# A change to a kernel

A Trainium2 kernel in Tile. Each change is traced through the code before it is run; then its result is given, and at the end why.

## The inputs

From the reference program:

~~~python
D_MODEL = 2048
BATCH = 1
SEQ = 256
DEPTH = 1
HEAD_DIM = 128
N_Q_HEADS = D_MODEL // HEAD_DIM
N_KV_HEADS = N_Q_HEADS // 4
Q_PER_KV = N_Q_HEADS // N_KV_HEADS
ATTN_WIDTH = N_Q_HEADS * HEAD_DIM
KV_WIDTH = N_KV_HEADS * HEAD_DIM
AXIS_ROPE_DIM = HEAD_DIM // 2
ROPE_THETA = 10000.0
Q_BLOCK = 128
FOURIER_GROUPS = 8
FOURIER_GROUP_DIM = 128
FOURIER_WIDTH = FOURIER_GROUPS * FOURIER_GROUP_DIM
N_BRANCHES = 2
IN_WIDTH = ATTN_WIDTH + 2 * KV_WIDTH + FOURIER_WIDTH + N_BRANCHES * D_MODEL
SPLIT_POINTS = [ATTN_WIDTH, ATTN_WIDTH + KV_WIDTH, ATTN_WIDTH + 2 * KV_WIDTH,
                ATTN_WIDTH + 2 * KV_WIDTH + FOURIER_WIDTH]
D_FF = ((8 * D_MODEL // 3 + 255) // 256) * 256
MACARON_WEIGHT = 0.5
GRID_W = 64
EPS = 1e-6
kernel_name = "hybrid_gated_fnet_axial_gqa_macaron"
_drawn_inputs = setup_inputs
def setup_inputs(seed: int = 0) -> dict:
    key = jax.random.key(seed)
    ks = jax.random.split(key, 21)
    def w(k, shape, fan_in):
        return jax.random.normal(k, shape, jnp.float32) * (fan_in ** -0.5)
    def gain(k, shape):
        return 1.0 + 0.05 * jax.random.normal(k, shape, jnp.float32)
    L = DEPTH
    return {
        "x": jax.random.normal(ks[0], (BATCH, SEQ, D_MODEL), jnp.float32),
        "ffn1_pre_g": gain(ks[1], (L, D_MODEL)),
        "ffn1_w_gate": w(ks[2], (L, D_MODEL, D_FF), D_MODEL),
        "ffn1_w_up": w(ks[3], (L, D_MODEL, D_FF), D_MODEL),
        "ffn1_w_down": w(ks[4], (L, D_FF, D_MODEL), D_FF),
        "ffn1_post_g": gain(ks[5], (L, D_MODEL)),
        "mix_pre_g": gain(ks[6], (L, D_MODEL)),
        "w_in": w(ks[7], (L, D_MODEL, IN_WIDTH), D_MODEL),
        "b_gate": 0.1 * jax.random.normal(ks[8], (L, N_BRANCHES, D_MODEL), jnp.float32),
        "q_norm_g": gain(ks[9], (L, HEAD_DIM)),
        "k_norm_g": gain(ks[10], (L, HEAD_DIM)),
        "w_attn_o": w(ks[11], (L, ATTN_WIDTH, D_MODEL), ATTN_WIDTH),
        "w_fourier": w(ks[12], (L, FOURIER_WIDTH, D_MODEL), FOURIER_WIDTH),
        "w_out": w(ks[13], (L, D_MODEL, D_MODEL), D_MODEL),
        "mix_post_g": gain(ks[14], (L, D_MODEL)),
        "ffn2_pre_g": gain(ks[15], (L, D_MODEL)),
        "ffn2_w_gate": w(ks[16], (L, D_MODEL, D_FF), D_MODEL),
        "ffn2_w_up": w(ks[17], (L, D_MODEL, D_FF), D_MODEL),
        "ffn2_w_down": w(ks[18], (L, D_FF, D_MODEL), D_FF),
        "ffn2_post_g": gain(ks[19], (L, D_MODEL)),
    }
def setup_inputs(seed=0):
    import zlib
    import numpy as np
    out = dict(_drawn_inputs(seed))
    spreads = {}
    factors = {'q_norm_g': 8.0, 'k_norm_g': 8.0, 'ffn2_post_g': 3.685}
    for name, (base, spread) in spreads.items():
        noise = np.random.default_rng([zlib.crc32(name.encode()), seed]).standard_normal(out[name].shape)
        drawn = base * np.exp(spread * noise) if base else spread * noise
        out[name] = __import__('jax').numpy.asarray(drawn.astype(out[name].dtype))
    for name, factor in factors.items():
        out[name] = (out[name] * factor).astype(out[name].dtype)
    return out
~~~

## The kernel

This version passes the check below. Parts that the changes do not touch are left out, as marked.

~~~python
import math
from contextlib import ExitStack
import numpy as np
import concourse.bass as bass
import concourse.tile as tile
from concourse import mybir
from concourse._compat import with_exitstack
F32 = mybir.dt.float32
F32R = mybir.dt.float32r
BF16 = mybir.dt.bfloat16
I32 = mybir.dt.int32
AF = mybir.ActivationFunctionType
ALU = mybir.AluOpType
AX = mybir.AxisListType
P = 128
D = 2048
S = 256
NT = S // P
KD = D // P
F = 5632
NB = 512
CK = 4
CW = CK * NB
HD = 128
NH = 16
NKV = 4
GROUPS = 8
GH = GROUPS // 2
HW = 64
OW = GH * (HW - 1)
PO = 2 * (HW - 1)
NS = 2 * GH
EW = OW + NS
NYR = 72
EPS = 1e-6
QSCALE = HD ** -0.5
WP = 2
RAW_BUFS = 5
RING = 6
RING_B8 = 2
RAW_B8 = (0, 2, 4, 6)
SPARE = (None, None, "chunk", "u")
SPARE_NEXT = ("b8", None, None, None)
B8 = 12
PLAIN = 2
BY_SEVEN = (0, 1, 2, 4, 5, 6)
CH = 3
WARM = 8
F_AHEAD = 4
BY_POOL = ()
@with_exitstack
def encoder_layer(
    ctx: ExitStack,
    tc: tile.TileContext,
    x, xgT,
    f1_gate, f1_up, f1_gu, f1_down, f1_post,
    mix_pre, w_in, w_f, b_gate, q_g, k_g, w_ao, w_fo, w_fn, w_out, mix_post,
    f2_pre, f2_gate, f2_up, f2_gu, f2_down, f2_post,
    rope_cos, rope_sin, dft_pos, dft_ch, dft_ones, dft_mid, ident_in,
    out,
):
    nc = tc.nc
    pool = lambda name, bufs, **k: ctx.enter_context(tc.tile_pool(name=name, bufs=bufs, **k))
    const = pool("const", 1)
    wraw = pool("wraw", RAW_BUFS)
    wring = pool("wring", RING)
    b8 = pool("b8", B8)
    chunk = pool("chunk", CH)
    wk = pool("wk", 8)
    xpool = pool("xpool", 3)
    sm = pool("sm", 8)
    pmm = pool("pmm", 5, space=bass.MemoryType.PSUM)
    ptr = pool("ptr", 3, space=bass.MemoryType.PSUM)
    V, A, T = nc.vector, nc.scalar, nc.tensor
    def load(dst, src):
        nc.sync.dma_start(dst, src)
    def big(name, dt=F32, shape=None):
        return b8.tile(shape or [P, D], dt, tag="b8", name=name)
    def work(name, shape=None):
        return wk.tile(shape or [P, NB], F32, tag="wk", name=name)
    def workr(name, shape=None):
        return wk.tile(shape or [P, NB], F32R, tag="wk", name=name)
    def small(name, n):
        if n < 4:
            return sm.tile([P, n], F32, tag="sm" + str(n), name=name)
        return sm.tile([P, 5], F32, tag="sm5", name=name)[:, 0:n]
    latest = {}
    def split(hi, lo, src):
        a = A.activation(hi, src, AF.Copy)
        v = V.tensor_tensor(out=lo, in0=src, in1=hi.bitcast(F32), op=ALU.subtract)
        latest["A"], latest["V"] = a.ins, v.ins
    def mm3(ps, lh, ll, rh, rl, first, last, onto=False):
        T.matmul(ps, lh, rh, start=first, stop=False, skip_group_check=onto)
        T.matmul(ps, lh, rl, start=False, stop=False, skip_group_check=onto)
        return T.matmul(ps, ll, rh, start=False, stop=last, skip_group_check=onto)
    ident = const.tile([P, P], F32, name="ident")
    def piece(src, k0, n, pools=None):
        shape, part = [P, WP, NB], slice(0, n)
        raw = wraw.tile(shape, F32, tag="raw", name="raw")[:, part, :]
        load(raw, src.rearrange("p (k c) -> p k c", k=CK)[:, k0:k0 + n, :])
        pl, th, tl = pools or (wring, "hi", "lo")
        hi = pl.tile(shape, F32R, tag=th, name="whi")[:, part, :]
        lo = pl.tile(shape, F32R, tag=tl, name="wlo")[:, part, :]
        split(hi, lo, raw)
        return [(hi[:, k, :], lo[:, k, :]) for k in range(n)]
    def pieces(src, spare=None):
        whole = {}
        def part(k0):
            if spare in (None, "chunk"):
                return piece(src, k0, WP, (chunk, "ch_hi", "ch_lo") if spare else None)
            if not whole:
                for c in ("h", "l"):
                    shape = [P, CK, NB]
                    whole[c] = big("w" + c, F32R, shape)
            raw = wraw.tile([P, WP, NB], F32, tag="raw", name="raw")
            load(raw[:], src.rearrange("p (k c) -> p k c", k=CK)[:, k0:k0 + WP, :])
            hi, lo = (whole[c][:, k0:k0 + WP, :] for c in "hl")
            split(hi, lo, raw[:])
            return [(hi[:, j, :], lo[:, j, :]) for j in range(WP)]
        return [lambda k0=k0: part(k0) for k0 in range(0, CK, WP)]
    def weights(src, spare=None):
        return [t for load_part in pieces(src, spare) for t in load_part()]
    def rsqrt_steps(ssq, n, inv, name, mult=1.0, pre=None):
        up = (8.0 / 3.0 / mult) ** 2
        a, y, t, w, q, z, t2, w2, r = (small(name + c, n) for c in "aytwqzuvr")
        i = sm.tile([P, n], I32, tag="smi" + str(n), name=name + "i")
        if pre is None:
            yield r, V.tensor_scalar(out=a[:], in0=ssq, scalar1=inv * up, scalar2=EPS * up, op0=ALU.mult, op1=ALU.add)
        else:
            yield r, V.scalar_tensor_tensor(out=a[:], in0=ssq, scalar=inv * up, in1=pre, op0=ALU.mult, op1=ALU.add)
        yield r, V.tensor_scalar(out=i[:], in0=a[:].bitcast(I32), scalar1=1, scalar2=None, op0=ALU.logical_shift_right)
        yield r, V.tensor_scalar(out=y[:].bitcast(I32), in0=i[:], scalar1=-1.0, scalar2=float(0x5F3759DF),
                                 op0=ALU.mult, op1=ALU.add)
        yield r, V.tensor_tensor(out=t[:], in0=y[:], in1=y[:], op=ALU.mult)
        yield r, V.tensor_tensor(out=w[:], in0=t[:], in1=a[:], op=ALU.mult)
        yield r, V.scalar_tensor_tensor(out=q[:], in0=w[:], scalar=-10.0 / 3.0, in1=w[:], op0=ALU.add, op1=ALU.mult)
        yield r, V.scalar_tensor_tensor(out=z[:], in0=q[:], scalar=5.0, in1=y[:], op0=ALU.add, op1=ALU.mult)
        yield r, V.tensor_tensor(out=t2[:], in0=z[:], in1=z[:], op=ALU.mult)
        yield r, V.scalar_tensor_tensor(out=w2[:], in0=t2[:], scalar=-0.5 * 9.0 / 64.0, in1=a[:],
                                        op0=ALU.mult, op1=ALU.mult)
        yield r, V.scalar_tensor_tensor(out=r[:], in0=w2[:], scalar=1.5, in1=z[:], op0=ALU.add, op1=ALU.mult)
    def rsqrt(*args, **kw):
        for r, _ in rsqrt_steps(*args, **kw):
            pass
        return r
    def transpose4(src, hi_dst, lo_dst):
        pt = ptr.tile([P, 4, P], F32, tag="tr", name="pt")
        for j in range(4):
            T.transpose(pt[:, j, :], src[:, j * P:(j + 1) * P], ident[:])
        split(hi_dst, lo_dst, pt[:])
    def new_chunk(name):
        return (chunk.tile([P, 4, S], F32R, tag="ch_hi", name=name + "h"),
                chunk.tile([P, 4, S], F32R, tag="ch_lo", name=name + "l"))
    def new_u(t):
        return tuple(big(f"u{c}{t}", F32R, [P, KD, P]) for c in "hl")
    def col_block(u, w, nb, between=(), at=()):
        at = list(at)
        ps = [pmm.tile([P, NB], F32, tag="mm", name="pc") for _ in range(NT)]
        step = KD / (len(between) + 1)
        done = 0
        for kg in range(KD // CK):
            wt = weights(w[nb, kg])
            for k in range(CK):
                kk = kg * CK + k
                while at and kk >= at[0][0]:
                    with tc.issue_after(mm.ins):
                        at.pop(0)[1]()
                if done < len(between) and kk >= (done + 1) * step:
                    if between[done]:
                        with tc.issue_after(mm.ins):
                            between[done]()
                    done += 1
# ... lines 173 to 175 left out
    def row_part(ch, wt, t, cb, y, first=False, part=slice(0, NB), onto=False):
        ps = pmm.tile([P, NB], F32, tag="mm", name="pr")[:, part]
        ts = slice(t * P, (t + 1) * P)
        dst = cbs(y[t], cb)[:, part]
        if onto:
            A.activation(ps, dst, AF.Copy)
        for k in range(CK):
            mm = mm3(ps, ch[0][:, k, ts], ch[1][:, k, ts], *(w[:, part] for w in wt[k]), not onto and k == 0, k == CK - 1, onto)
        if onto:
            return mm, ps
        if first:
            A.activation(dst, ps, AF.Copy)
        else:
            V.tensor_tensor(out=dst, in0=ps, in1=dst, op=ALU.add)
        return mm
    def row_block(ch, w, rb, y, first, between=(), inside={}):
        for cb in range(D // NB):
            wt = weights(w[rb, cb])
            if cb < len(between) and between[cb]:
                with tc.issue_after(mm.ins):
                    between[cb]()
            for t in range(NT):
                if (cb, t) in inside:
                    with tc.issue_after(mm.ins):
                        inside[cb, t]()
                mm = row_part(ch, wt, t, cb, y, first)
    def row_blocks(chs, w, rb, y, between=()):
        for cb in range(D // NB):
            if cb < len(between) and between[cb]:
                with tc.issue_after(mm.ins):
                    between[cb]()
            ps = [pmm.tile([P, NB], F32, tag="mm", name="pr") for _ in range(NT)]
            for i, ch in enumerate(chs):
                wt = weights(w[rb + i, cb])
                for t in range(NT):
                    ts = slice(t * P, (t + 1) * P)
                    for k in range(CK):
                        mm = mm3(ps[t][:], ch[0][:, k, ts], ch[1][:, k, ts], *wt[k],
                                 i == 0 and k == 0, i == len(chs) - 1 and k == CK - 1)
            for t in range(NT):
                A.activation(cbs(y[t], cb), ps[t][:], AF.Copy)
    def last_rows(ch, w, rb, y, norm, nxt=None, w_next=None):
        ws = [weights(w[rb, cb], spare=SPARE[cb]) for cb in range(D // NB)]
        def row(t, cb):
            mm, ps = row_part(ch, ws[cb], t, cb, y, onto=True)
            norm.block(t, cb, ps)
            return mm
        if nxt is None:
            for t in range(NT):
                for i, (lo, n) in enumerate(norm.parts):
                    cb, part = lo // NB, slice(lo % NB, lo % NB + n)
                    _, ps = row_part(ch, ws[cb], t, cb, y, part=part, onto=True)
                    norm.block(t, i, ps)
                norm.sums(t)
                norm.scale(t)
                for i in range(len(norm.parts)):
                    norm.add(t, i)
            return None
        parts = [pieces(w_next[kg], SPARE_NEXT[kg]) for kg in range(KD // CK)]
        wn = [part() for part in parts[0]]
        for cb in range(D // NB):
            row(0, cb)
        norm.sums(0)
        def give(t, *bs):
            for b in bs:
                norm.add(t, b)
            for b in bs:
                nxt.times(t, b)
        def turn_behind(mm, t, *bs):
            with tc.issue_after(mm.ins):
                for b in bs:
                    nxt.turn(t, b)
        ps = [pmm.tile([P, NB], F32, tag="mm", name="pc") for _ in range(NT)]
        def col(t, kg):
            for k in range(kg * CK, kg * CK + CK):
                hi, lo = wn[k // WP][k % WP]
                mm = mm3(ps[t][:], nxt.u[t][0][:, k, :], nxt.u[t][1][:, k, :], hi, lo, k == 0, k == KD - 1)
            return mm
        def more(kg, i):
            wn.append(parts[kg][i]())
        with tc.manual_schedule(engines={mybir.EngineType.DVE}):
            more(1, 0)
            norm.scale(0)
            row(1, 0)
            give(0, 0)
# ... lines 261 to 265 left out
            mm = row(1, 3)
            more(1, 1)
            turn_behind(mm, 0, 1, 2)
            mm = col(0, 0)
            more(2, 0)
            norm.sums(1)
            nxt.squares(0)
            def in_chain():
                yield
                more(2, 1)
                yield
                yield
                turn_behind(mm, 0, 3)
            norm.scale(1, beside=in_chain())
            col(0, 1)
            more(3, 0)
            give(1, 0)
            more(3, 1)
            mm = col(0, 2)
            turn_behind(mm, 1, 0)
# ... lines 286 to 294 left out
    def bcast(src, name):
        g = big(name)
        load(g[:], src.partition_broadcast(P))
        return g
    def cbs(a, cb):
        return a[:, cb * NB:(cb + 1) * NB]
    class PostNorm:
        def __init__(self, y, h, g_post, half, store=None):
            self.y, self.h, self.g, self.half, self.store = y, h, g_post, half, store
            ends = [0, 512, 1024, 1536, 1792, D] if store else range(0, D + 1, NB)
            self.parts = [(a, b - a) for a, b in zip(ends, ends[1:])]
            self.ssq = [small(f"ssq{t}", len(self.parts)) for t in range(NT)]
            self.pre, self.c = {}, {}
        def part(self, a, i):
            lo, n = self.parts[i]
            return a[:, lo:lo + n]
        def block(self, t, i, ps):
            y = self.part(self.y[t], i)
            junk = work("junk", [P, self.parts[i][1]])
            sq = A.activation(junk[:], ps, AF.Square, accum_out=self.ssq[t][:, i:i + 1])
            if self.store:
                A.activation(y, ps, AF.Copy)
                nc.gpsimd.tensor_tensor(out=y, in0=y, in1=self.part(self.g, i), op=ALU.mult)
                return
            m = V.tensor_tensor(out=y, in0=ps, in1=self.part(self.g, i), op=ALU.mult)
            tc.add_manual_dep(m.ins, sq.ins.name, mybir.DependencyInfo(mybir.DependencyClass.Sync, mybir.DependencyReason.DATA),
                              reason="one reader of a PSUM bank at a time")
        def sums(self, t):
            up = (8.0 / 3.0 / self.half) ** 2
            tot = small("tot", 1)
            V.tensor_reduce(out=tot[:], in_=self.ssq[t][:, 0:len(self.parts) - 1], axis=AX.X, op=ALU.add)
            self.pre[t] = small("pre", 1)
            V.tensor_scalar(out=self.pre[t][:], in0=tot[:], scalar1=up / D, scalar2=EPS * up, op0=ALU.mult, op1=ALU.add)
        def scale(self, t, beside=()):
            beside = iter(beside)
            last = self.ssq[t][:, len(self.parts) - 1:len(self.parts)]
            for self.c[t], _ in rsqrt_steps(last, 1, 1.0 / D, "c", self.half, pre=self.pre[t][:]):
                next(beside, None)
            for _ in beside:
                pass
        def add(self, t, i):
            h = self.part(self.h[t], i)
            V.scalar_tensor_tensor(out=h, in0=self.part(self.y[t], i), scalar=self.c[t][:, 0:1], in1=h,
                                   op0=ALU.mult, op1=ALU.add)
            if self.store:
                self.store(t, *self.parts[i])
    class NextInput:
        def __init__(self, y, h, g_pre):
            self.y, self.h, self.g = y, h, g_pre
            self.u, self.rs, self.ssq = {}, {}, {}
        def times(self, t, b):
            eng = nc.gpsimd if (t, b) in BY_POOL else V
            eng.tensor_tensor(out=cbs(self.y[t], b), in0=cbs(self.h[t], b), in1=cbs(self.g, b), op=ALU.mult)
        def turn(self, t, b):
            if t not in self.u:
                self.u[t] = new_u(t)
            bs = slice(4 * b, 4 * b + 4)
            transpose4(cbs(self.y[t], b), self.u[t][0][:, bs, :], self.u[t][1][:, bs, :])
        def finish(self):
            self.squares(1)
            for _ in zip(self.root(0), self.root(1)):
                pass
        def squares(self, t):
            self.ssq[t] = small("ssn", 4)
            for b in range(4):
                junk = work("junk")
                A.activation(junk[:], cbs(self.h[t], b), AF.Square, accum_out=self.ssq[t][:, b:b + 1])
        def root(self, t):
            tot = small("tot", 1)
            yield V.tensor_reduce(out=tot[:], in_=self.ssq[t][:], axis=AX.X, op=ALU.add)
            for self.rs[t], _ in rsqrt_steps(tot[:], 1, 1.0 / D, f"r{t}"):
                yield
    class Forms:
        def __init__(self, u, rs):
            self.u, self.rs, self.seven, self.plain = u, rs, {}, {}
            self.rooms, self.used, self.size, self.full = [], 0, 0, 0
        def put(self, src):
            out, n = [], src.shape[1]
            while len(out) < n:
                if self.used == self.size:
# ... lines 375 to 377 left out
                    else:
                        rest = xpool.tile([P, 4, P], F32R, tag="xt", name="frest")
                        self.rooms, self.used, self.size = [rest[:, 0:2, :], rest[:, 2:4, :]], 0, 2
                a = len(out)
                m = min(n - a, self.size - self.used)
                hi, lo = (r[:, self.used:self.used + m, :] for r in self.rooms)
                split(hi, lo, src[:, a:a + m, :])
                out += [(hi[:, i, :], lo[:, i, :]) for i in range(m)]
                self.used += m
            return out
        def rows(self):
            pt = ptr.tile([P, NT, P], F32, tag="tr", name="pt")
            for t in range(NT):
                b = work("b", [P, P])
                V.tensor_scalar(out=b[:], in0=ident[:], scalar1=0.0, scalar2=self.rs[t][:, 0:1], op0=ALU.mult, op1=ALU.add)
                T.transpose(pt[:, t, :], b[:], ident[:])
            self.r = work("r", [P, S])
            A.activation(self.r[:], pt[:].rearrange("p t c -> p (t c)"), AF.Copy)
        def chunk(self, kg):
            ks = slice(kg * CK, (kg + 1) * CK)
            a = chunk.tile([P, CK, S], F32, tag="ch_hi", name="un")
            for t in range(NT):
                V.tensor_tensor(out=a[:, :, t * P:(t + 1) * P], in0=self.u[t][0][:, ks, :].bitcast(F32),
                                in1=self.u[t][1][:, ks, :].bitcast(F32), op=ALU.add)
            V.tensor_tensor(out=a[:], in0=a[:], in1=self.r[:].unsqueeze(1).to_broadcast([P, CK, S]), op=ALU.mult)
            for q in range(CK // 2):
                pair = kg * CK // 2 + q
                if pair in BY_SEVEN:
                    f = chunk.tile([P, 7, P], F32, tag="ch_lo", name="sf")
                    k0, k1 = 2 * q, 2 * q + 1
                    a11, a12, a21, a22 = a[:, k0, 0:P], a[:, k1, 0:P], a[:, k0, P:S], a[:, k1, P:S]
                    A.activation(f[:, 0:2, :], a[:, k0:k1 + 1, 0:P], AF.Copy)
                    A.activation(f[:, 2, :], a22, AF.Copy, scale=-1.0)
                    V.tensor_tensor(out=f[:, 3, :], in0=a21, in1=a22, op=ALU.add)
                    V.tensor_tensor(out=f[:, 4, :], in0=f[:, 3, :], in1=a11, op=ALU.subtract)
                    V.tensor_tensor(out=f[:, 5, :], in0=a11, in1=a21, op=ALU.subtract)
                    V.tensor_tensor(out=f[:, 6, :], in0=a12, in1=f[:, 4, :], op=ALU.subtract)
                    self.seven[pair] = self.put(f[:])
                else:
                    four = self.put(a[:, 2 * q:2 * q + 2, :].rearrange("p k (t c) -> p (k t) c", t=NT))
                    for i in range(2):
                        self.plain[2 * pair + i] = four[NT * i:NT * i + NT]
    turn = {"n": 0, "more": False}
    def ring(src):
        n = src.shape[1]
        i = turn["n"] = (turn["n"] + 1) % (RING + RING_B8)
        if turn["more"] and i % 4 == 1:
            both = big("w2", F32R, [P, 2, WP, NB])
            hi, lo = both[:, 0], both[:, 1]
        else:
            hi = wring.tile([P, WP, NB], F32R, tag="hi", name="whi")
            lo = wring.tile([P, WP, NB], F32R, tag="lo", name="wlo")
        split(hi[:, 0:n, :], lo[:, 0:n, :], src)
        return [(hi[:, i, :], lo[:, i, :]) for i in range(n)]
    def raw_piece(src, i):
        raw = wraw.tile([P, WP, NB], F32, tag="raw", name="raw")
        load(raw[:], src.rearrange("p (i k c) -> p i k c", k=WP, c=NB)[:, i])
        return raw
    class Line:
        def __init__(self):
            self.queue, self.held = [], False
        def feed(self, ready, use, *then, hold=False):
            while len(self.queue) >= RING + RING_B8 * turn["more"]:
                self.next()
            self.queue.append([ready, use, then, hold])
            if not self.held:
                self.prepare()
        def prepare(self):
            for step in self.queue:
                if step[0]:
                    weights, step[0] = step[0](), None
                    step[1] = lambda use=step[1], weights=weights: use(weights)
        def next(self):
            if self.queue[0][0]:
                self.prepare()
            _, use, then, self.held = self.queue.pop(0)
            use()
            for work_ in then:
                work_()
        def end(self):
            while self.queue:
                self.next()
    def swiglu(line, forms, w, hs):
        ps, begun, x = {}, set(), {}
        def mul(n, a, b, last=False):
            if n not in ps:
                ps[n] = ptr.tile([P, NB], F32, tag="tr", name="pc") if n in ("p5", "p7", "p1") else                     pmm.tile([P, NB], F32, tag="mm", name="pc")
            mm3(ps[n][:], *a, *b, n not in begun, last)
            begun.add(n)
        def raw(pair, i):
            return raw_piece(w[pair // 2], pair % 2 * 2 + i)
        def plain(pair, i, *then, hold=False):
            def use(b):
                for t in range(NT):
                    for j in range(2):
                        k = 2 * pair + j
                        mul("gu"[i] + str(t), forms.plain[k][t], b[j], k == KD - 1)
            line.feed(lambda: ring(raw(pair, i)[:]), use, *then, hold=hold)
        def minus(out, a, b):
            V.tensor_tensor(out=out, in0=a, in1=b, op=ALU.subtract)
        def add(out, a, b):
            if out not in x:
                x[out] = work(out)
            V.tensor_tensor(out=x[out][:], in0=ps[a][:], in1=x[b][:], op=ALU.add)
        def copy():
            x["x1"] = work("x1")
            A.activation(x["x1"][:], ps["p1"][:], AF.Copy)
        def silu(t):
            g = x["x" + "13"[t]]
            A.activation(g[:], g[:], AF.Silu)
        def times(t):
            g, up = x["x" + "13"[t]], x["x" + "25"[t]]
            V.tensor_tensor(out=up[:], in0=up[:], in1=g[:], op=ALU.mult)
            hs.append(up)
        def seven(pair, between=None, *then):
            a11, a12, na22, s1, s2, s3, s4 = forms.seven[pair]
            end = pair == BY_SEVEN[-1]
            h = {}
            def first():
                t = chunk.tile([P, WP, NB], F32, tag=("ch_hi", "ch_lo")[BY_SEVEN.index(pair) % 2], name="t13")
                if turn["more"] and pair in RAW_B8:
                    four = big("raw4", F32, [P, 2 * WP, NB])
                    load(four[:], w[pair // 2].rearrange("p (i k c) -> p i k c", i=2, c=NB)[:, pair % 2])
                    ra, rb = four[:, 0:WP, :], four[:, WP:, :]
                    minus(t[:], four[:, 1:3, :], ra)
                else:
                    ra, rb = raw(pair, 0), raw(pair, 1)
                    minus(t[:, 0, :], ra[:, 1, :], ra[:, 0, :])
                    minus(t[:, 1, :], rb[:, 0, :], ra[:, 1, :])
                h.update(ra=ra, rb=rb, t=t)
                b = ring(rb[:])
                minus(ra[:, 1, :], rb[:, 0, :], t[:, 0, :])
                return b
            def second():
                b = ring(h["t"][:])
                minus(h["t"][:, 0, :], h["ra"][:, 1, :], h["rb"][:, 1, :])
                return b
            def two(n, a, m, b, last):
                def use(ws):
                    mul(n, a, ws[0], last)
                    mul(m, b, ws[1], last)
                return use
            line.feed(first, two("u0", s4, "g0", a12, False))
            line.feed(second, two("p5", s1, "p7", s3, end), hold=end)
            if between:
                between()
            line.feed(lambda: ring(h["ra"][:]), two("p1", a11, "p6", s2, end), *then[0:2], hold=end)
            line.feed(lambda: ring(h["t"][:, 0:1, :]), lambda ws: mul("g1", na22, ws[0]), *then[2:], hold=end)
        sums = [copy, lambda: add("x2", "p6", "x1"), lambda: add("x3", "p7", "x2"), lambda: add("x2", "p5", "x2"),
                lambda: add("x5", "p5", "x3")]
        gates = [lambda: add("x1", "g0", "x1"), lambda: add("x3", "g1", "x3"), lambda: silu(0), lambda: silu(1)]
        ups = [lambda: add("x2", "u0", "x2"), lambda: times(0), lambda: add("x5", "u1", "x5"), lambda: times(1)]
        for kg in range(KD // CK):
            a, b = 2 * kg, 2 * kg + 1
            if kg == KD // CK - 1:
                seven(a, None, *sums)
                plain(b, 0, *gates, hold=True)
                plain(b, 1, *ups)
            elif b in BY_SEVEN:
                seven(a)
                seven(b)
            else:
                seven(a, lambda: plain(b, 0))
                plain(b, 1)
    def row_line(line, ch, w, rb, y, way, ahead):
        rooms = {(0, 0): (ptr, "tr"), (1, 0): (ptr, "tr"), (1, 1): (ptr, "tr")} if way != "set" else {}
        for cb in range(D // NB):
            ps = []
            def use(b, i, cb=cb, ps=ps):
                if i == 0:
                    if cb in ahead:
                        ahead[cb]()
                    for t in range(NT):
                        pool, tag = rooms.get((cb, t), (pmm, "mm"))
                        ps.append(pool.tile([P, NB], F32, tag=tag, name="pr"))
                for t in range(NT):
                    for j in range(WP):
                        k = i * WP + j
                        mm3(ps[t][:], ch[0][:, k, t * P:(t + 1) * P], ch[1][:, k, t * P:(t + 1) * P], *b[j],
                            k == 0, k == CK - 1)
            def out(t, cb=cb, ps=ps):
                dst = cbs(y[t], cb)
                if way == "set":
                    A.activation(dst, ps[t][:], AF.Copy)
                elif way == "dma":
                    part = work("part")
                    A.activation(part[:], ps[t][:], AF.Copy)
                    nc.gpsimd.dma_start(dst, part[:], accum_op=ALU.add)
                else:
                    V.tensor_tensor(out=dst, in0=ps[t][:], in1=dst, op=ALU.add)
            for i in range(CK // WP):
                line.feed(lambda i=i, cb=cb: ring(raw_piece(w[rb, cb], i)[:]), lambda b, i=i, use=use: use(b, i),
                          *([lambda t=t, out=out: out(t) for t in range(NT)] if i == CK // WP - 1 else []))
    def ffn(u, rs, wg, wu, wgu, wd, yname, tail, gate0, w_next=None, early=()):
        nblk = F // NB
        forms = Forms(u, rs)
        def turn_h(ch, hs):
            for t in range(NT):
                ts = slice(t * P, (t + 1) * P)
                transpose4(hs[t], ch[0][:, :, ts], ch[1][:, :, ts])
        chs = []
        for f in range(PLAIN):
            if f == 0:
                pg = gate0()
                pu = col_block(u, wu, 0, between=early)
            else:
                pg = col_block(u, wg, f, between=[forms.rows, lambda: forms.chunk(0), lambda: forms.chunk(1)])
                pu = col_block(u, wu, f, between=[lambda: forms.chunk(2)])
            hs = []
            for t in range(NT):
                sg = work("sg")
                A.activation(sg[:], pg[t][:], AF.Silu, scale=rs[t][:, 0:1])
                h = work("h")
                V.scalar_tensor_tensor(out=h[:], in0=pu[t][:], scalar=rs[t][:, 0:1], in1=sg[:],
                                       op0=ALU.mult, op1=ALU.mult)
                hs.append(h)
            chs.append(new_chunk("hT"))
            if f == 0:
                turn_h(chs[0], hs)
        y = [big(yname + str(t)) for t in range(NT)]
        line = Line()
        with tc.manual_schedule(engines={mybir.EngineType.DVE, mybir.EngineType.Activation, mybir.EngineType.PE}):
            for f in range(PLAIN, nblk + 1):
                if f == nblk:
                    norm, nxt = tail(y)
                def ahead(hs=hs, f=f):
                    chs.append(new_chunk("hT")) if f > PLAIN else None
                    turn_h(chs[-1], hs)
                before = {D // NB - 1: ahead}
                if f == PLAIN:
                    before[0] = lambda: forms.chunk(KD // CK - 1)
                way = "set" if f == PLAIN else "dma" if f < nblk else "add"
                row_line(line, chs[-1] if f > PLAIN else chs[0], wd, f - 2, y, way, before)
                if f < nblk:
                    hs = []
                    turn["more"] = f < nblk - 1
                    swiglu(line, forms, wgu[f - PLAIN], hs)
            line.end()
        return last_rows(chs[-1], wd, nblk - 1, y, norm, nxt, w_next), nxt
    warm = small("warm", 1)
    V.memset(warm[:], 0.0)
    A.activation(warm[:], warm[:], AF.Silu)
    zero = wk.tile([P, NB], BF16, tag="wk", name="zero")
    V.memset(zero[:], 0.0)
    idle = [pmm.tile([P, NB], F32, tag="mm", name="idle") for _ in range(5)]
    for i in range(WARM):
        T.matmul(idle[i % 5][:], zero[:, 0:P], zero[:], start=True, stop=True)
    u = [new_u(t) for t in range(NT)]
    h, rs = {}, {}
    def gate0():
        ps = [pmm.tile([P, NB], F32, tag="mm", name="pc") for _ in range(NT)]
        for kk, n in [(0, 1), (1, 1)] + [(k, 2) for k in range(2, KD, 2)]:
            wt = piece(f1_gate[0, kk // CK], kk % CK, n)
            xt = xpool.tile([P, 2, S + 1], F32, tag="xt", name="xt")[:, 0:n, :]
            load(xt, xgT[:, kk:kk + n, :])
            xv = xt[:, :, 0:S].rearrange("p k (t c) -> p k t c", t=NT)
            for k in range(n):
                for t in range(NT):
                    uh, ul = u[t][0][:, kk + k, :], u[t][1][:, kk + k, :]
                    A.activation(uh, xv[:, k, t, :], AF.Copy, scale=xt[:, k, S:S + 1])
                    V.scalar_tensor_tensor(out=ul, in0=xv[:, k, t, :], scalar=xt[:, k, S:S + 1],
                                           in1=uh.bitcast(F32), op0=ALU.mult, op1=ALU.subtract)
                    mm3(ps[t][:], uh, ul, *wt[k], kk + k == 0, kk + k == KD - 1)
            if kk == 8:
                load(ident[:], ident_in)
        return ps
    def root_of_x(t):
        xt = big(f"x{t}")
        load(xt[:], x[t * P:(t + 1) * P, :])
        junk = big("junk8")
        ssq = small("ssx", 1)
        A.activation(junk[:], xt[:], AF.Square, accum_out=ssq[:])
        rs[t] = rsqrt(ssq[:], 1, 1.0 / D, f"r{t}")
    def tail(y):
        for t in range(NT):
            h[t] = big(f"h{t}")
            load(h[t][:], x[t * P:(t + 1) * P, :])
        g_post, g_pre = bcast(f1_post, "gpost1"), bcast(mix_pre, "gpre1")
        return PostNorm(y, h, g_post, 0.5), NextInput(y, h, g_pre)
    pk, nxt = ffn(u, rs, f1_gate, f1_up, f1_gu, f1_down, "y", tail, gate0, w_in[4],
                  early=[lambda t=t: root_of_x(t) for t in range(NT)])
    u, rs = nxt.u, nxt.rs
    spill = [nc.dram_tensor(f"h_spill{t}", [P, D], F32, kind="Internal").ap() for t in range(NT)]
    for t in range(NT):
# ... lines 662 to 669 left out
    def tables():
        for nm, g in (("q", gq), ("k", gk)):
            gc = const.tile([P, NT, HD], F32, name="gc" + nm)
            gs = const.tile([P, NT, HD], F32, name="gs" + nm)
# ... lines 674 to 682 left out
    def norm_rope(ps, nm, t):
# ... lines 684 to 690 left out
        V.tensor_scalar(out=r[:], in0=r[:], scalar1=rs[t][:, 0:1], scalar2=None, op0=ALU.mult)
        for j, c in enumerate(heads):
            A.activation(q[:, c], ps[t][:, c], AF.Copy, scale=r[:, j:j + 1])
        q3 = q[:].rearrange("p (j c) -> p j c", j=4)
        o = work("o")
        V.tensor_tensor(out=o[:].rearrange("p (j c) -> p j c", j=4), in0=q3,
                        in1=gc[:, t, :].unsqueeze(1).to_broadcast([P, 4, HD]), op=ALU.mult)
# ... lines 698 to 703 left out
        V.tensor_tensor(out=o[:], in0=o[:], in1=tmp[:], op=ALU.add)
# ... lines 705 to 708 left out
    o0 = const.tile([P, KD], F32, name="o0")
    dcol = const.tile([P, GROUPS // 2 + 1], F32, name="dcol")
    def fold_tokens(b):
        a, e, o = work("ua"), work("ue"), work("uo")
        A.activation(a[:], cbs(nxt.y[0], b), AF.Copy, scale=rs[0][:, 0:1])
        for dst, op in ((e, ALU.add), (o, ALU.subtract)):
            V.scalar_tensor_tensor(out=dst[:], in0=cbs(nxt.y[1], b), scalar=rs[1][:, 0:1], in1=a[:], op0=ALU.mult, op1=op)
        bs = slice(4 * b, 4 * b + 4)
        for n, src in enumerate((e, o)):
            pt = ptr.tile([P, 4, P], F32, tag="tr", name="pt")
            for j in range(4):
                T.transpose(pt[:, j, :], src[:, j * P:(j + 1) * P], ident[:])
            split(ueo[n][0][:, bs, :], ueo[n][1][:, bs, :], pt[:])
            if n == 1:
                A.activation(o0[:, bs], pt[:, :, 0], AF.Copy, scale=-1.0 / math.sqrt(S * P))
    def turn_k(t):
        ts = slice(t * P, (t + 1) * P)
        transpose4(kro[t], kT[:, 0, :, ts], kT[:, 1, :, ts])
    def constant(src, n):
        raw = work("draw", [P, n])
        load(raw[:], src)
        return raw
    WE, WO = P + 2, P
    dps = const.tile([P, 2, WE + WO], F32R, name="dps")
    split(dps[:, 0, :], dps[:, 1, :], constant(dft_pos, WE + WO)[:])
    dcs = const.tile([P, 2, 2 * P], F32R, name="dcs")
    split(dcs[:, 0, :], dcs[:, 1, :], constant(dft_ch, 2 * P)[:])
    odd = const.tile([P, WE], F32R, name="odd")
    A.activation(odd[:], constant(dft_ones[:, 0:WE], WE)[:], AF.Copy)
    first = const.tile([P, P], F32R, name="first")
    A.activation(first[:], constant(dft_ones[:, WE:WE + P], P)[:], AF.Copy)
    alt = xpool.tile([P, GROUPS // 2, NYR], F32R, tag="xt", name="alt")
    A.activation(alt[:].rearrange("p a b -> p (a b)"), constant(dft_ones[:, WE + P:], GROUPS // 2 * NYR)[:], AF.Copy)
    mid = xpool.tile([NS, 2 * P + 2 * NYR], F32R, tag="xt", name="mid")
    mraw = work("mraw", [NS, 2 * P + 2 * NYR])
    load(mraw[:], dft_mid)
    A.activation(mid[:], mraw[:], AF.Copy)
    fs, fraw = [], {}
    z2 = xpool.tile([P, 2, EW], F32, tag="xt", name="zs")
    zs = [z2[:, b, :] for b in range(2)]
    pfold = {}
    def add_on_the_way(dst, src):
        nc.gpsimd.dma_start(dst, src, accum_op=ALU.add)
    def load_f(k):
        raw = chunk.tile([P, 2, NB], F32, tag=("ch_hi", "ch_lo")[k % 2], name="fraw")
        src = w_f[k].rearrange("p (b c) -> p b c", b=2)
        load(raw[:], src)
        add_on_the_way(raw[:, :, 0:OW], src[:, :, EW:NB])
        fraw[k] = raw
    def fold_f(k):
        if k == 0:
            pfold[0] = pmm.tile([P, NB], F32, tag="mm", name="pe")
            pfold[1] = ptr.tile([P, NB], F32, tag="tr", name="pe")
        if k + F_AHEAD < KD:
            load_f(k + F_AHEAD)
        raw = fraw.pop(k)
        with tc.issue_after(latest["V"]):
            V.scalar_tensor_tensor(out=raw[:, :, EW:NB], in0=raw[:, :, EW:NB], scalar=-2.0, in1=raw[:, :, 0:OW],
                                   op0=ALU.mult, op1=ALU.add)
        hi = wring.tile([P, 2, NB], F32R, tag="hi", name="whi")
        lo = wring.tile([P, 2, NB], F32R, tag="lo", name="wlo")
        split(hi[:], lo[:], raw[:])
        e, o = slice(0, EW), slice(EW, NB)
        for b in range(2):
            mm = mm3(pfold[b][:, e], ueo[0][0][:, k, :], ueo[0][1][:, k, :], hi[:, b, e], lo[:, b, e], k == 0, False)
            with tc.issue_after(mm.ins):
                mm3(pfold[b][:, o], ueo[1][0][:, k, :], ueo[1][1][:, k, :], hi[:, b, o], lo[:, b, o], False, k == KD - 1)
        with tc.issue_after(latest["V"]):
            if k == 0:
                V.tensor_scalar(out=z2[:], in0=raw[:, :, e], scalar1=o0[:, k:k + 1], scalar2=None, op0=ALU.mult)
            else:
                V.scalar_tensor_tensor(out=z2[:], in0=raw[:, :, e], scalar=o0[:, k:k + 1], in1=z2[:],
                                       op0=ALU.mult, op1=ALU.add)
        if k == KD - 1:
            fs.extend(chunk.tile([P, 2, NB], F32R, tag="ch_" + c, name="f" + c[0]) for c in ("hi", "lo"))
            for b in range(2):
                split(fs[0][:, b, :], fs[1][:, b, :], pfold[b][:])
    folds = list(range(KD))
    def folds_at(n):
        now = [folds.pop(0) for _ in range(n)]
        return [(1 + i * KD // n, lambda k=k: fold_f(k)) for i, k in enumerate(now)]
    foT = []
    def fourier_positions(b):
        zh, zl = workr("zh", [P, EW]), workr("zl", [P, EW])
        split(zh[:], zl[:], zs[b])
        pa = ptr.tile([P, NB], F32, tag="tr", name="pa")
# ... lines 795 to 803 left out
        po = ptr.tile([P, NB], F32, tag="tr", name="pa")
# ... lines 805 to 814 left out
    def fourier_channels(b, i, a):
        (ah, al), (oh, ol) = a
        j = 2 * b + i
        if j == 0:
            foT.append(new_chunk("foT"))
            pmid[0] = ptr.tile([P, NB], F32, tag="tr", name="pn")
        pb = ptr.tile([P, NB], F32, tag="tr", name="pb")
# ... lines 822 to 840 left out
    mids = const.tile([NYR, P], F32R, name="mids")
    def fourier_parts():
        held = {}
        def positions(b):
            held[b] = fourier_positions(b)
        return [lambda: positions(0), lambda: fourier_channels(0, 0, held[0]), lambda: fourier_channels(0, 1, held[0]),
                lambda: positions(1), lambda: fourier_channels(1, 0, held[1]), lambda: fourier_channels(1, 1, held[1])]
    def turn_q(ch, q, t):
        ts = slice(t * P, (t + 1) * P)
        transpose4(q[t], ch[0][:, :, ts], ch[1][:, :, ts])
    def attn_scores(j, ch, t, ps):
# ... lines 852 to 854 left out
        for hh in range(2):
            sc = ptr.tile([P, 2, S], F32, tag="tr", name="sc")
# ... lines 857 to 872 left out
    def attn_parts(j, ps, ch):
        held, po = [], {}
        def turn_p(hh, i):
            pt = ptr.tile([P, NT, S], F32, tag="tr", name="pt")
            for kt in range(NT):
                for t in range(NT):
                    T.transpose(pt[:, kt, t * P:(t + 1) * P], ps[t, hh][:, i, kt * P:(kt + 1) * P], ident[:])
            ph, pl = workr("ph", [P, NT, S]), workr("pl", [P, NT, S])
            split(ph[:], pl[:], pt[:])
            return ph, pl
        def values(hh, i, ph, pl):
            if i == 0:
                po[hh] = ptr.tile([P, 2, S], F32, tag="tr", name="po")
            js = slice(j * HD, (j + 1) * HD)
            for kt in range(NT):
                mm3(po[hh][:, i, :], vs[:, 0, kt, js], vs[:, 1, kt, js], ph[:, kt, :], pl[:, kt, :], kt == 0, kt == NT - 1)
            if i == 1:
                split(ch[0][:, 2 * hh:2 * hh + 2, :], ch[1][:, 2 * hh:2 * hh + 2, :], po[hh][:])
        def part(n):
            new = turn_p(*divmod(n, 2)) if n < 4 else None
            if n > 0:
                values(*divmod(n - 1, 2), *held.pop())
            held.append(new)
        return [lambda n=n: part(n) for n in range(5)]
    def gate(nb, dst, cb, between=(), at=()):
        ps = col_block(u, w_in, nb, between=between, at=at)
        bg = work("bg")
        load(bg[:], b_gate[:, (nb - 6) * NB:(nb - 5) * NB].partition_broadcast(P))
        for t in range(NT):
            z = work("z")
            V.scalar_tensor_tensor(out=z[:], in0=ps[t][:], scalar=rs[t][:, 0:1], in1=bg[:], op0=ALU.mult, op1=ALU.add)
            A.activation(cbs(dst[t], cb), z[:], AF.Sigmoid)
    ready = {}
    def fourier_weights(cb):
        acc = xpool.tile([P, NB], F32, tag="xt", name="acc")
        nraw, wn = xpool.tile([P, NB], F32, tag="xt", name="nraw"), workr("wn")
        load(nraw[0:NYR, :], w_fn[cb])
        A.activation(wn[0:NYR, :], nraw[0:NYR, :], AF.Copy)
        V.tensor_tensor(out=wn[32:40, :], in0=nraw[32:40, :], in1=wn[32:40, :].bitcast(F32), op=ALU.subtract)
        forms = []
        for j in range(4):
            raw = wraw.tile([P, 2, NB], F32, tag="raw", name="raw")
# ... lines 915 to 918 left out
            hi = wring.tile([P, 2, NB], F32R, tag="hi", name="whi")
            lo = wring.tile([P, 2, NB], F32R, tag="lo", name="wlo")
# ... lines 921 to 928 left out
    def fourier_out(cb):
        acc, nraw, wn, forms = ready.pop(cb)
        pe, po = (pmm.tile([P, NB], F32, tag="mm", name="pf") for _ in range(2))
        for j, (hi, lo) in enumerate(forms):
# ... lines 933 to 935 left out
        V.scalar_tensor_tensor(out=acc[g, :], in0=nraw[g, :], scalar=dcol[g, 4:5], in1=acc[g, :], op0=ALU.mult, op1=ALU.add)
# ... lines 937 to 960 left out
    gate(11, mB, 1, at=folds_at(4), between=[lambda t=t: qs.append(norm_rope(pq, "q", t)) for t in range(NT)])
    gate(12, mB, 2, at=folds_at(4), between=[lambda t=t: turn_k(t) for t in range(NT)])
    gate(13, mB, 3, at=folds_at(4))
    yA, zA = ([big(f"{n}{t}") for t in range(NT)] for n in ("yA", "zA"))
    mT = []
    def merged(cb):
        mT.append(new_chunk("mT"))
        for t in range(NT):
            m = work("m")
            V.tensor_tensor(out=m[:], in0=cbs(yA[t], cb), in1=cbs(zA[t], cb), op=ALU.mult)
            V.tensor_tensor(out=m[:], in0=m[:], in1=cbs(mB[t], cb), op=ALU.add)
            ts = slice(t * P, (t + 1) * P)
            transpose4(m, mT[cb][0][:, :, ts], mT[cb][1][:, :, ts])
    oT = {}
    for j in range(4):
        ps, qT = {}, new_chunk("qT")
# ... lines 977 to 1004 left out
    norm, nxt = PostNorm(y, h2, g_post, 1.0), NextInput(y, h2, g_pre)
# ... lines 1006 to 1010 left out
    spill2 = [nc.dram_tensor(f"h2_spill{t}", [P, D], F32, kind="Internal").ap() for t in range(NT)]
    h3 = {}
    def finish():
        nxt.finish()
        for t in range(NT):
            load(spill2[t], h2[t][:])
    def store(t, lo, n):
        nc.sync.dma_start(out[t * P:(t + 1) * P, lo:lo + n], h3[t][:, lo:lo + n])
    def tail(y):
        for t in range(NT):
            h3[t] = big(f"h3{t}")
            load(h3[t][:], spill2[t])
        return PostNorm(y, h3, bcast(f2_post, "gpost3"), 0.5, store), None
    ffn(nxt.u, nxt.rs, f2_gate, f2_up, f2_gu, f2_down, "yf", tail, lambda: pg, early=[finish])
_OUTS = [((S, D), "float32")]
def _constants():
# ... lines 1027 to 1029 left out
    col = np.tile(np.arange(64, dtype=f32), rows)
# ... lines 1031 to 1057 left out
        for at in (0, 32, 64):
# ... lines 1059 to 1069 left out
def _mirror(a):
    return np.concatenate([a[:P + 1], a[:P:-1]], 0)
def _f_parts(w):
    w = w.reshape(KD, P, 2, GH, P)
    lead = w.shape[:3]
    parts = [w[..., 1:HW].reshape(*lead, -1), w[..., 0], w[..., HW], w[..., :HW:-1].reshape(*lead, -1)]
    return np.ascontiguousarray(np.concatenate(parts, -1)).reshape(KD, P, 2 * NB)
def _fo_parts(w):
    w = w.reshape(GROUPS // 2, 2, P, D // NB, NB)
    mirror = np.concatenate([np.zeros_like(w[:, :, 0:1]), w[:, :, :HW:-1]], 2)
    a = np.stack([w[:, :, 0:HW], mirror], 0).reshape(2, GROUPS // 2, P, D // NB, NB)
    a = np.ascontiguousarray(a.transpose(3, 1, 2, 0, 4)).reshape(D // NB, GROUPS // 2, P, 2 * NB)
    n = np.zeros((D // NB, NYR, NB), w.dtype)
    mid = w[:, :, HW].reshape(GROUPS, D // NB, NB).transpose(1, 0, 2)
    for at in (0, 32, 64):
        n[:, at:at + GROUPS] = mid
    return a, n
def _cols(w):
    k, n = w.shape
    return np.ascontiguousarray(
        w.reshape(k // (CK * P), CK, P, n // NB, NB).transpose(3, 0, 2, 1, 4)).reshape(n // NB, k // (CK * P), P, CW)
def _pairs(g, u):
    cut = lambda w: w[:, PLAIN * NB:].reshape(KD // 2, 2, P, -1, NB).transpose(3, 0, 1, 2, 4)
    g, u = cut(g), cut(u)
    out = np.stack([g[:, :, 0], g[:, :, 1], u[:, :, 0], u[:, :, 1]], 3)
    for q in BY_SEVEN:
        out[:, q] = np.stack([g[:, q, 0], u[:, q, 0], u[:, q, 1], g[:, q, 1]], 2)
    out = out.reshape(-1, KD // CK, 2, P, 4 * NB).transpose(0, 1, 3, 2, 4)
    return np.ascontiguousarray(out).reshape(-1, KD // CK, P, 2 * CW)
def _rows(w):
    k, n = w.shape
    return np.ascontiguousarray(
        w.reshape(k // (CK * P), CK, P, n // NB, NB).transpose(0, 3, 2, 1, 4)).reshape(k // (CK * P), n // NB, P, CW)
def kernel(**inputs):
# ... lines 1104 to 1133 left out
    for name, a in arrays.items():
        feeds["in_" + name] = a
        args[name] = nc.dram_tensor("in_" + name, a.shape, mybir.dt.from_np(a.dtype), kind="ExternalInput").ap()
    args["out"] = nc.dram_tensor("out_0_dram", (S, D), F32, kind="ExternalOutput").ap()
# ... lines 1138 to 1142 left out
~~~

## The check

Each version is built for the chip and then run in the instruction-level simulator with its race detector on. The run must end, and the outputs must be finite and agree with the reference within bounds. A version can fail by a data race, a semaphore race, a deadlock, NaN or inf, wrong values, a read of memory that it has not written, or a refusal by the build. The simulator fills memory that was never written with NaN and refuses most reads of bytes that still belong to an earlier tile. Tile gives a tile its slot at its first write; tiles of one tag take their slots in the order in which the code first writes them, while other ready work may be reordered; a deadlock over slots is found when the kernel is built.

## Change 1, to the kernel above

~~~diff
--- before.py
+++ after.py
@@ -47,7 +47,7 @@
 CH = 3
 WARM = 8
 F_AHEAD = 4
-BY_POOL = ()
+BY_POOL = ((0, 1), (1, 0))
 @with_exitstack
 def encoder_layer(
     ctx: ExitStack,
@@ -343,8 +343,7 @@
             self.y, self.h, self.g = y, h, g_pre
             self.u, self.rs, self.ssq = {}, {}, {}
         def times(self, t, b):
-            eng = nc.gpsimd if (t, b) in BY_POOL else V
-            eng.tensor_tensor(out=cbs(self.y[t], b), in0=cbs(self.h[t], b), in1=cbs(self.g, b), op=ALU.mult)
+            V.tensor_tensor(out=cbs(self.y[t], b), in0=cbs(self.h[t], b), in1=cbs(self.g, b), op=ALU.mult)
         def turn(self, t, b):
             if t not in self.u:
                 self.u[t] = new_u(t)
@@ -418,7 +417,8 @@
                     for i in range(2):
                         self.plain[2 * pair + i] = four[NT * i:NT * i + NT]
     turn = {"n": 0, "more": False}
-    def ring(src):
+    late = []
+    def ring(src, later=False):
         n = src.shape[1]
         i = turn["n"] = (turn["n"] + 1) % (RING + RING_B8)
         if turn["more"] and i % 4 == 1:
@@ -427,8 +427,18 @@
         else:
             hi = wring.tile([P, WP, NB], F32R, tag="hi", name="whi")
             lo = wring.tile([P, WP, NB], F32R, tag="lo", name="wlo")
-        split(hi[:, 0:n, :], lo[:, 0:n, :], src)
+        if later:
+            A.activation(hi[:], src, AF.Copy)
+            late.append((lo, src, hi))
+        else:
+            split(hi[:, 0:n, :], lo[:, 0:n, :], src)
         return [(hi[:, i, :], lo[:, i, :]) for i in range(n)]
+    def low_parts(after):
+        while late:
+            lo, src, hi = late.pop(0)
+            op = nc.gpsimd.tensor_tensor(out=lo[:], in0=src, in1=hi[:].bitcast(F32), op=ALU.subtract)
+            tc.add_manual_dep(op.ins, after.name, mybir.DependencyInfo(mybir.DependencyClass.Sync, mybir.DependencyReason.DATA),
+                              reason="beside sums that read PSUM")
     def raw_piece(src, i):
         raw = wraw.tile([P, WP, NB], F32, tag="raw", name="raw")
         load(raw[:], src.rearrange("p (i k c) -> p i k c", k=WP, c=NB)[:, i])
@@ -478,7 +488,7 @@
         def add(out, a, b):
             if out not in x:
                 x[out] = work(out)
-            V.tensor_tensor(out=x[out][:], in0=ps[a][:], in1=x[b][:], op=ALU.add)
+            return V.tensor_tensor(out=x[out][:], in0=ps[a][:], in1=x[b][:], op=ALU.add).ins
         def copy():
             x["x1"] = work("x1")
             A.activation(x["x1"][:], ps["p1"][:], AF.Copy)
@@ -523,7 +533,7 @@
                 between()
             line.feed(lambda: ring(h["ra"][:]), two("p1", a11, "p6", s2, end), *then[0:2], hold=end)
             line.feed(lambda: ring(h["t"][:, 0:1, :]), lambda ws: mul("g1", na22, ws[0]), *then[2:], hold=end)
-        sums = [copy, lambda: add("x2", "p6", "x1"), lambda: add("x3", "p7", "x2"), lambda: add("x2", "p5", "x2"),
+        sums = [copy, lambda: low_parts(add("x2", "p6", "x1")), lambda: add("x3", "p7", "x2"), lambda: add("x2", "p5", "x2"),
                 lambda: add("x5", "p5", "x3")]
         gates = [lambda: add("x1", "g0", "x1"), lambda: add("x3", "g1", "x3"), lambda: silu(0), lambda: silu(1)]
         ups = [lambda: add("x2", "u0", "x2"), lambda: times(0), lambda: add("x5", "u1", "x5"), lambda: times(1)]
@@ -566,7 +576,8 @@
                 else:
                     V.tensor_tensor(out=dst, in0=ps[t][:], in1=dst, op=ALU.add)
             for i in range(CK // WP):
-                line.feed(lambda i=i, cb=cb: ring(raw_piece(w[rb, cb], i)[:]), lambda b, i=i, use=use: use(b, i),
+                line.feed(lambda i=i, cb=cb: ring(raw_piece(w[rb, cb], i)[:], later=way == "dma" and (cb, i) in BY_POOL),
+                          lambda b, i=i, use=use: use(b, i),
                           *([lambda t=t, out=out: out(t) for t in range(NT)] if i == CK // WP - 1 else []))
     def ffn(u, rs, wg, wu, wgu, wd, yname, tail, gate0, w_next=None, early=()):
         nblk = F // NB
@@ -596,23 +607,26 @@
                 turn_h(chs[0], hs)
         y = [big(yname + str(t)) for t in range(NT)]
         line = Line()
+        end = []
         with tc.manual_schedule(engines={mybir.EngineType.DVE, mybir.EngineType.Activation, mybir.EngineType.PE}):
             for f in range(PLAIN, nblk + 1):
-                if f == nblk:
-                    norm, nxt = tail(y)
                 def ahead(hs=hs, f=f):
                     chs.append(new_chunk("hT")) if f > PLAIN else None
                     turn_h(chs[-1], hs)
                 before = {D // NB - 1: ahead}
+                if f == nblk:
+                    before[1] = lambda: end.extend(tail(y))
                 if f == PLAIN:
                     before[0] = lambda: forms.chunk(KD // CK - 1)
+                turn["more"] = PLAIN <= f - 1 < nblk - 1
                 way = "set" if f == PLAIN else "dma" if f < nblk else "add"
                 row_line(line, chs[-1] if f > PLAIN else chs[0], wd, f - 2, y, way, before)
                 if f < nblk:
                     hs = []
-                    turn["more"] = f < nblk - 1
+                    turn["more"] = True
                     swiglu(line, forms, wgu[f - PLAIN], hs)
             line.end()
+        norm, nxt = end
         return last_rows(chs[-1], wd, nblk - 1, y, norm, nxt, w_next), nxt
     warm = small("warm", 1)
     V.memset(warm[:], 0.0)
~~~

### Trace

**Step 1. The diff, hunk by hunk.**
- Constants: `BY_POOL` goes from empty to `((0, 1), (1, 0))`.
- `NextInput.times`: always `V`; the Pool choice is dropped.
- `ring`: a `later` mode writes only `hi` on ScalarE and queues `(lo, src, hi)` in `late`. `low_parts(after)` subtracts on GpSimd, with a manual dependency. Buffers: `wring` tags "hi"/"lo", b8 `w2`, `raw`.
- `add` returns the instruction.
- `sums[1]` wraps its add in `low_parts`.
- `row_line`: `later` is set for way "dma" and `(cb, i)` in `BY_POOL`.
- `ffn`: `tail(y)` moves into the use of cb 1 of the last row line through `end`; `turn["more"]` is set before `row_line` and again before `swiglu`. b8 occupancy changes for f = 10 and 11.

**Step 2. `times`.** The old `BY_POOL` was empty, so the engine was always `V`. The new line is the same instruction. Closed, including the new meaning of the constant: its only remaining reader is `row_line`.

**Step 3. Is every queued low part written before its matmul is traced?** Take f = 3, where `turn["more"]` is True, so the queue limit is 6 + 2 = 8. The last feeds of `swiglu(2)` are pair 6's S1 to S4, then P0 and P1. kg 2 has pairs 4 and 5, both seven. After P1 the queue is [5S3, 5S4, S1, S2, S3, S4, P0, P1].
- Feed R00 pops 5S3, R01 pops 5S4, R10 pops S1. None of those popped has hold, so R00, R01 and R10 are prepared at once. R01 and R10 go through `later`, and `late` has two entries.
- Feed R11 pops S2 (`hold=end` is True); R11 stays unprepared.
- Feed R20 pops S3: matmuls into p1 and p6, then `then[0:2]`, that is `copy` and `low_parts(add("x2", "p6", "x1"))`. Both low parts are traced here.
- S4, P0, P1 and R00 come out before R01 is used.

So the reads in `mm3(..., *b[j], ...)` of R01 and R10 follow the GpSimd writes in program order, and Tile records a true dependency. The written bytes are `lo[:]`, all [P, 2, 512].

**Step 4. Middle and last trips.** A block makes 24 + 4 + 8 = 36 ring calls, and 36 mod 4 = 0, so the same positions take `w2` in each f. f = 4 to 10 repeat step 3. At f = 11 way is "add", so `later` is False, `late` is empty and the loop in `low_parts` does nothing. At f = 2 way is "set". No entry is left over into the second `ffn`.

**Step 5. Does the delayed first write of `lo` upset the slot order of tag "lo"?** Between the preparation of R10 and `low_parts`, `held` is True, and `next` calls `prepare` only if `queue[0][0]` is still set; S2 and S3 are already prepared. So no other "lo" tile is first written in between: the order is R00, R01, R10, R11. Eight queued pieces hold two in `w2` and six in `wring`, matching `RING`. A `w2` piece gets its slot with the `hi` write. No inversion exists.

**Step 6. Can the wait chain close on itself?** The GpSimd op waits for the VectorE add, which waits for S3's matmuls, all earlier. Its sources are raw tiles: pair 6 is in `RAW_B8`, so P0, P1, R00, R01 and R10 take five `raw` slots. R11's load needs a freed slot; P0's is freed by its split, and R11 is traced after P1 is popped. GpSimd's own queue also issues the accumulate DMAs. This f's DMA of cb 0 needs R01's matmuls, hence the low part, so it cannot become ready ahead of it; the previous f's DMAs depend on earlier ScalarE copies only. No cycle.

**Step 7. Is the GpSimd instruction legal, and is the manual dependency the right way round?** Operands: `lo` F32R, `src` F32 and `hi` viewed as F32, all SBUF; the Trainium skill's PSUM page bars GpSimd only from PSUM operands. All have 128 partitions and matching [P, 2, 512]. The float32r output is a format that VectorE's same op already writes; the skill does not say anything separate for GpSimd's write of it, so a small doubt stays. `tc.add_manual_dep(op.ins, after.name, ...)` follows the form in `PostNorm.block`, where the first waits for the named second; `after` is the `.ins` returned by `add`, so `.name` exists. The op is elementwise and each Q7 core reads its own partitions, so there is no cross-core hazard; its inputs come from DMA and ScalarE, which Tile waits for.

**Step 8. Does anyone overwrite `src` before GpSimd reads it?** For row pieces `src` is a fresh raw tile, touched by nothing but its load, the `hi` copy and this subtraction. The in-place `minus` edits concern `seven`'s own tiles. Release follows all accessors. Closed.

**Step 9. `turn["more"]`.** nblk = 5632/512 = 11. Row lines: f = 2 gives 2 <= 1, False; f = 3 to 10 True; f = 11 gives 10 < 10, False. `swiglu` is True for f = 2 to 10, where f = 10 used to be False. At f = 11 the limit falls to 6: feeding R00 pops 5S3, 5S4 and S1, leaving S2, S3, S4, P0, P1, then R00: six pieces, which fit `wring` even if none is in `w2`. The flag ends False, as before, for the second `ffn`.

**Step 10. Does b8 still fit when f = 10 uses `w2` and `raw4` and the tail takes slots?** Before, the tail's loads preceded row line 11, hence False at f = 10. Now the tail is traced at the use of R(1,0) of f = 11. By then P1 has been used, so every reader of the forms, of `w2` and of `raw4` is earlier in the program, and at f = 11 no new `w2` is taken. The live b8 tiles are y's two; the tail adds h0, h1, gpost, gpre, or three in the second `ffn`. `put` is partly left out, but the forms' room is the same as at f = 9, and these tiles are released before the tail in program order. The DMA loads wait only on earlier work.

**Step 11. Is `end` filled before it is unpacked?** `use` with i == 0 calls `ahead[1]` for cb 1, and `line.end()` empties the queue. Both tails return two values, the second being `(PostNorm, None)`. `norm, nxt = end` therefore succeeds. `before` still holds key 3; at f = 11 key 1 is added. `PostNorm`'s small tiles are only written in `last_rows`, still after. h3's load now stands later after the write of `spill2`.

**Step 12. Weighing.** No fault has been found. The riskiest new access is TensorE's read of R01's and R10's `lo`, written late by GpSimd; it is closed by `*then[0:2]` on S3, which runs `low_parts` before R01 can leave the queue. Residual doubt rests on the float32r write by GpSimd and on slot scheduling. The forecast is that the check will pass.

Verdict before the run: it passes the check (chance of passing: 84 in 100).

### Result

The version passed the check. It also gave the right result on a Trainium2 chip.

## Why change 1 passed

A near version deadlocked:

~~~text
DeadlockException: Deadlock detected!
Tile whi_6369 (needed by I-6371, InstActivation from kernel.py::89) is waiting for a slot of tag 'hi' of pool 'wring' (bufs=6); all of that tag's slots are held by whi_5851, whi_5856, whi_6162, whi_6273, whi_6305, whi_6336.
Tile raw_6544 (needed by I-6545, InstDMACopy from kernel.py::76) is waiting for a slot of tag 'raw' (without tag= or offset=, a tile's tag is its name) of pool 'wraw' (bufs=5); all of that tag's slots are held by raw_5849, raw_5854, raw_6367, raw_6375, raw_6538.
[cut]
~~~

From that version to this one:

~~~diff
--- before.py
+++ after.py
@@ -577,5 +577,5 @@
                     V.tensor_tensor(out=dst, in0=ps[t][:], in1=dst, op=ALU.add)
             for i in range(CK // WP):
-                line.feed(lambda i=i, cb=cb: ring(raw_piece(w[rb, cb], i)[:], later=way != "set" and (cb, i) in BY_POOL),
+                line.feed(lambda i=i, cb=cb: ring(raw_piece(w[rb, cb], i)[:], later=way == "dma" and (cb, i) in BY_POOL),
                           lambda b, i=i, use=use: use(b, i),
                           *([lambda t=t, out=out: out(t) for t in range(NT)] if i == CK // WP - 1 else []))
~~~

The fragile point is pairing each queued low part with a drain that comes before its matmul. `low_parts` runs only in `sums`, behind pair 6's third piece. For f = 3 to 10 the limit is 8: R00, R01 and R10 are prepared as 5S3, 5S4 and S1 leave, and S3's `*then[0:2]` then runs `low_parts` before R01 leaves the queue.

At f = 11 the limit is 6. Feeding R00 pops 5S3, 5S4 and S1; feeding R01 pops S2, whose `hold=end` stops preparation. S3 therefore drains an empty list, and R01 and R10 are prepared only once P1 is popped. No `swiglu` follows in that `ffn`. `later=way == "dma"` keeps f = 11 (way "add") on `split`.

The near version's `way != "set"` queued them there. Their `hi` and `raw` slots then stay held until a drain in the second `ffn`, behind work needing those slots. The message shows tags 'hi' and 'raw' full; whi_5851 and whi_5856 with raw_5849 and raw_5854 are likely those two pieces, as it does not name them so. The rule, that a slot is held until its tile's last access, comes from Tile's release of a tile and the message.

The trace in hindsight. The forecast was right. Steps 3 and 4 decided it: step 3 recounted the drain for f = 3, and step 4 found `late` empty at f = 11 because way is "add".

Step 5 is false where it says "the order is R00, R01, R10, R11" for tag "lo": R00 is the 29th ring call after the 28 of `swiglu`, so `i % 4 == 1` sends it to `w2`; the tag gets R01, R10, R11.

Step 6 is false in "depend on earlier ScalarE copies only": from f = 5 on, the previous f's accumulating DMA also follows an earlier accumulate into the same `dst`.

The pass settles the doubts on GpSimd's float32r write and on slots. Step 10 rested partly on the left-out `put`.

To carry over. When a change queues part of a tile's work for a later step to drain, check for every trip, above all the last with its smaller queue limit, that a drain comes after the queueing and before the first reader.
